# A change to a kernel

A Trainium2 kernel in Tile. Each change is traced through the code before it is run; then its result is given, and at the end why.

## The inputs

From the reference program:

~~~python
D_MODEL = 2048
BATCH = 1
SEQ = 256
DEPTH = 1
HEAD_DIM = 128
MIX_WIDTH = D_MODEL
MOBA_WIDTH = MIX_WIDTH // 2
MOBA_HEADS = MOBA_WIDTH // HEAD_DIM
MOBA_BLOCK = 256
MOBA_TOPK = 3
MOBA_QCHUNK = 32
DIFF_WIDTH = MIX_WIDTH - MOBA_WIDTH
DIFF_V_DIM = 2 * HEAD_DIM
DIFF_HEADS = DIFF_WIDTH // DIFF_V_DIM
DIFF_QK_DIM = HEAD_DIM
DIFF_QK_WIDTH = DIFF_HEADS * 2 * DIFF_QK_DIM
DIFF_QBLOCK = 128
IN_SIZES = (MOBA_WIDTH, MOBA_WIDTH, MOBA_WIDTH, DIFF_QK_WIDTH, DIFF_QK_WIDTH, DIFF_WIDTH)
IN_WIDTH = sum(IN_SIZES)
N_GROUPS = 4
EXPERTS_PER_GROUP = 8
N_EXPERTS = N_GROUPS * EXPERTS_PER_GROUP
EXPERT_TOPK = 2
D_EXPERT = D_MODEL // 4
RMS_EPS = 1e-6
ALIBI_MAX_BIAS = 8.0
kernel_name = "hymba_moba_diffattn_hmoe"
_drawn_inputs = setup_inputs
def setup_inputs(seed: int = 0) -> dict:
    key = jax.random.key(seed)
    ks = jax.random.split(key, 20)
    f32 = jnp.float32
    nrm = lambda k, shape, s: jax.random.normal(k, shape, f32) * s
    L = DEPTH
    return {
        "x": jax.random.normal(ks[0], (BATCH, SEQ, D_MODEL), f32),
        "norm_mix_w": 1.0 + nrm(ks[1], (L, D_MODEL), 0.02),
        "w_in": nrm(ks[2], (L, D_MODEL, IN_WIDTH), D_MODEL ** -0.5),
        "lambda_q1": nrm(ks[3], (L, DIFF_QK_DIM), 0.1),
        "lambda_k1": nrm(ks[4], (L, DIFF_QK_DIM), 0.1),
        "lambda_q2": nrm(ks[5], (L, DIFF_QK_DIM), 0.1),
        "lambda_k2": nrm(ks[6], (L, DIFF_QK_DIM), 0.1),
        "diff_subln_w": 1.0 + nrm(ks[7], (L, DIFF_V_DIM), 0.02),
        "w_out": nrm(ks[8], (L, MIX_WIDTH, D_MODEL), MIX_WIDTH ** -0.5),
        "norm_ffn_w": 1.0 + nrm(ks[9], (L, D_MODEL), 0.02),
        "w_router_group": nrm(ks[10], (L, D_MODEL, N_GROUPS), D_MODEL ** -0.5),
        "b_router_group": nrm(ks[11], (L, N_GROUPS), 0.01),
        "w_router_expert": nrm(ks[12], (L, D_MODEL, N_EXPERTS), D_MODEL ** -0.5),
        "b_router_expert": nrm(ks[13], (L, N_EXPERTS), 0.01),
        "w_gate": nrm(ks[14], (L, N_EXPERTS, D_MODEL, D_EXPERT), D_MODEL ** -0.5),
        "w_up": nrm(ks[15], (L, N_EXPERTS, D_MODEL, D_EXPERT), D_MODEL ** -0.5),
        "w_down": nrm(ks[16], (L, N_EXPERTS, D_EXPERT, D_MODEL), D_EXPERT ** -0.5),
        "norm_final_w": 1.0 + nrm(ks[17], (D_MODEL,), 0.02),
    }
def setup_inputs(seed=0):
    import zlib
    import numpy as np
    out = dict(_drawn_inputs(seed))
    spreads = {}
    factors = {'b_router_group': 8.0,
     'b_router_expert': 11.331,
     'norm_final_w': 22.642,
     'diff_subln_w': 3.133,
     'norm_ffn_w': 3.766}
    for name, (base, spread) in spreads.items():
        noise = np.random.default_rng([zlib.crc32(name.encode()), seed]).standard_normal(out[name].shape)
        drawn = base * np.exp(spread * noise) if base else spread * noise
        out[name] = __import__('jax').numpy.asarray(drawn.astype(out[name].dtype))
    for name, factor in factors.items():
        out[name] = (out[name] * factor).astype(out[name].dtype)
    return out
~~~

## The kernel

This version passes the check below. Parts that the changes do not touch are left out, as marked.

~~~python
from contextlib import ExitStack
import concourse.bass as bass
import concourse.tile as tile
from concourse import mybir
from concourse.bass import ds
from concourse.masks import make_identity
from concourse._compat import with_exitstack
F32 = mybir.dt.float32
F32R = mybir.dt.float32r
BF16 = mybir.dt.bfloat16
I32 = mybir.dt.int32
AF = mybir.ActivationFunctionType
ALU = mybir.AluOpType
AX = mybir.AxisListType
PSUM = bass.MemoryType.PSUM
P = 128
T = 256
NTT = T // P
D = 2048
NK = D // P
W_IN = 6144
CH = 512
NDC = D // CH
EPS = 1e-6
LAMBDA_INIT = 0.8 - 0.6
QSCALE = P ** -0.5
MASK = -1e30
NE = 32
NGRP = 4
EPG = 8
F = 512
NF = F // P
C = 32
EB = 4
NITEM = 16
N_RING = 12
QA, KA, VA, QB, KB, VB = (i * 1024 for i in range(6))
def row_broadcast(src, offset, n):
    return bass.AP(tensor=src.tensor, offset=src.offset + offset, ap=[[0, P], [1, n]])
@with_exitstack
def hybrid_trunk_kernel(ctx: ExitStack, tc: tile.TileContext, x, norm_mix_w, w_in, lambda_q1, lambda_k1,
                        lambda_q2, lambda_k2, diff_subln_w, w_out, norm_ffn_w, w_router_group,
                        b_router_group, w_router_expert, b_router_expert, w_gate, w_up, w_down,
                        norm_final_w, out):
    nc = tc.nc
    x, out, w_in, w_out = x[0], out[0], w_in[0], w_out[0]
    w_gate, w_up, w_down = w_gate[0], w_up[0], w_down[0]
    const = ctx.enter_context(tc.tile_pool(name="const", bufs=1))
    big = ctx.enter_context(tc.tile_pool(name="big", bufs=1))
    work = ctx.enter_context(tc.tile_pool(name="work", bufs=2))
    psum = ctx.enter_context(tc.tile_pool(name="psum", bufs=4, space=PSUM))
    uid = [0]
    def nm(s):
        uid[0] += 1
        return f"{s}_{uid[0]}"
    def ps(tag, shape):
        return psum.tile(shape, F32, tag=tag, name=nm("ps" + tag), bufs=4)
    def wt(tag, shape, dtype=F32, bufs=2):
        return work.tile(shape, dtype, tag=tag, name=nm(tag), bufs=bufs)
    def ring(shape, dtype=F32):
        return big.tile(shape, dtype, tag="ring", name=nm("ring"), bufs=N_RING)
    def ct(shape, name, dtype=F32):
        return const.tile(shape, dtype, name=name)
    def rsqrt(dst, v, tag):
        n = list(dst.shape)
        t = wt(tag, n, bufs=1)
        nc.vector.tensor_scalar(dst.bitcast(I32), v.bitcast(I32), -0.5, 1597463007.0, op0=ALU.mult, op1=ALU.add)
        for _ in range(3):
            nc.vector.tensor_mul(t, dst, dst)
            nc.vector.tensor_mul(t, t, v)
            nc.vector.tensor_scalar(t, t, -0.5, 1.5, op0=ALU.mult, op1=ALU.add)
            nc.vector.tensor_mul(dst, dst, t)
    xa = const.tile([P, NTT, D], F32, name="xa")
    x_v = x.rearrange("(a p) d -> p a d", p=P)
    def load_x(c):
        nc.sync.dma_start(xa[:, :, c * CH:(c + 1) * CH], x_v[:, :, c * CH:(c + 1) * CH])
    load_x(0)
    rows = wt("junk", [34, P], bufs=1)
    nc.scalar.dma_start(rows[0:16, :], norm_mix_w[0].rearrange("(k p) -> k p", p=P))
    nc.scalar.dma_start(rows[16:18, :], diff_subln_w[0].rearrange("(k p) -> k p", p=P))
    nc.scalar.dma_start(rows[18:34, :], norm_ffn_w[0].rearrange("(k p) -> k p", p=P))
    ident = ct([P, P], "ident")
    make_identity(nc, ident)
    cols = ct([P, 34], "cols")
    pc = ps("B", [P, 34])
    nc.tensor.transpose(pc, rows, ident[0:34, 0:34])
    nc.vector.tensor_copy(cols, pc)
    nmix, nsub, nffn = cols[:, 0:16], cols[:, 16:18], cols[:, 18:34]
    xh = [ring([P, 8, T], F32R) for _ in range(2)]
    xl = [ring([P, 8, T], F32R) for _ in range(2)]
    ssx = ct([P, NTT, NDC], "ssx")
    def x_chunk(c):
        for kp in range(2 * c, 2 * c + 2):
            pt = ps("B", [P, 2, T])
            for k in range(2):
                kt = 2 * kp + k
                for t in range(NTT):
                    nc.tensor.transpose(pt[:, k, t * P:(t + 1) * P], xa[:, t, kt * P:(kt + 1) * P], ident)
            for k in range(2):
                kt = 2 * kp + k
                h, l = xh[kt // 8][:, kt % 8, :], xl[kt // 8][:, kt % 8, :]
                nc.scalar.activation(h, pt[:, k, :], AF.Copy, scale=nmix[:, kt:kt + 1])
                nc.vector.scalar_tensor_tensor(l, pt[:, k, :], nmix[:, kt:kt + 1], h.bitcast(F32),
                                               op0=ALU.mult, op1=ALU.subtract)
    def x_stats(c):
        for t in range(NTT):
            junk = wt("junk", [P, CH], bufs=1)
            nc.scalar.activation(junk, xa[:, t, c * CH:(c + 1) * CH], AF.Square,
                                 accum_out=ssx[:, t, c:c + 1])
    def load_w(src, k0, c0, nk=4, parts=1):
        piece = ring([P, nk, CH])
        n = nk // parts
        for i in range(parts):
            nc.sync.dma_start(piece[:, i * n:(i + 1) * n, :],
                              src[(k0 + i * n) * P:(k0 + (i + 1) * n) * P, c0:c0 + CH]
                              .rearrange("(k p) c -> p k c", p=P))
        return piece
    def product(pts, lh, ll, piece, first, last):
        for kp in range(2):
            whl = wt("w8", [P, 2, 2, CH], F32R)
            wh, wl = whl[:, 0], whl[:, 1]
            w = piece[:, 2 * kp:2 * kp + 2, :]
            nc.scalar.activation(wh, w, AF.Copy)
            nc.vector.tensor_tensor(wl, w, wh.bitcast(F32), op=ALU.subtract)
            for k in range(2):
                kt = 2 * kp + k
                st, sp = first and kt == 0, last and kt == 3
                for t in range(NTT):
                    nc.tensor.matmul(pts[t], lh(kt, t), wh[:, k, :], start=st, stop=False)
                    nc.tensor.matmul(pts[t], lh(kt, t), wl[:, k, :], start=False, stop=False)
                    nc.tensor.matmul(pts[t], ll(kt, t), wh[:, k, :], start=False, stop=sp)
    def x_lhs(tiles, q):
        return lambda kt, t: tiles[(4 * q + kt) // 8][:, (4 * q + kt) % 8, t * P:(t + 1) * P]
    rstd = ct([P, NTT], "rstd")
    rstdq = ct([P, NTT], "rstdq")
    def make_rstd():
        v = wt("var", [P, NTT], bufs=1)
        nc.vector.tensor_reduce(v, ssx, axis=AX.X, op=ALU.add)
        nc.vector.tensor_scalar(v, v, 1.0 / D, EPS, op0=ALU.mult, op1=ALU.add)
        rsqrt(rstd, v, "rsq_a")
        nc.vector.tensor_scalar(rstdq, rstd, QSCALE, None, op0=ALU.mult)
    def project(col0, dst, scale, first=False):
        pts = [ps("A", [P, CH]) for _ in range(NTT)]
        for q in range(4):
            if first and q > 0:
                load_x(q)
            piece = load_w(w_in, 4 * q, col0, parts=2 if first and q == 0 else 1)
            if first:
                x_chunk(q)
            product(pts, x_lhs(xh, q), x_lhs(xl, q), piece, q == 0, q == 3)
        if first:
            for q in range(4):
                x_stats(q)
            make_rstd()
        for t in range(NTT):
            nc.scalar.activation(dst[:, t, :], pts[t], AF.Copy, scale=scale[:, t:t + 1])
    dist = ct([P, 3 * P], "dist")
    lam = ct([P, 1], "lam")
    def attention_consts():
        nc.gpsimd.iota(dist[:, 0:P], pattern=[[1, P]], base=0, channel_multiplier=-1,
                       allow_small_or_imprecise_dtypes=True)
        nc.gpsimd.iota(dist[:, P:3 * P], pattern=[[1, T]], base=-P, channel_multiplier=-1,
                       allow_small_or_imprecise_dtypes=True)
        nc.gpsimd.affine_select(dist[:, 0:P], dist[:, 0:P], pattern=[[-1, P]], compare_op=ALU.is_ge,
                                fill=MASK, base=0, channel_multiplier=1)
        nc.gpsimd.affine_select(dist[:, P:3 * P], dist[:, P:3 * P], pattern=[[-1, T]], compare_op=ALU.is_ge,
                                fill=MASK, base=P, channel_multiplier=1)
        lv = wt("junk", [P, 4, P], bufs=1)
        for i, v in enumerate((lambda_q1, lambda_q2, lambda_k1, lambda_k2)):
            nc.scalar.dma_start(lv[:, i, :], row_broadcast(v, 0, P))
        nc.vector.tensor_mul(lv[:, 0:2, :], lv[:, 0:2, :], lv[:, 2:4, :])
        ls = wt("lams", [P, 2], bufs=1)
        nc.vector.tensor_reduce(ls, lv[:, 0:2, :], axis=AX.X, op=ALU.add)
        nc.scalar.activation(ls, ls, AF.Exp)
        nc.vector.tensor_sub(lam, ls[:, 0:1], ls[:, 1:2])
        nc.vector.tensor_scalar(lam, lam, LAMBDA_INIT, None, op0=ALU.add)
    QT = (slice(0, P), slice(P, 3 * P))
    def bias_of(slope):
        b = wt("bias", [P, 3 * P])
        nc.gpsimd.tensor_scalar(b, dist, slope, None, op0=ALU.mult)
        return b
    def softmax(qk, c0, bias):
        pt = ps("B", [P, 2, T])
        for i in range(2):
# ... lines 185 to 188 left out
        sc = ps("B", [P, 3 * P])
# ... lines 190 to 192 left out
        mx = wt("smax", [P, NTT], bufs=4)
# ... lines 194 to 203 left out
    def transposed(pr):
        pt = ps("B", [P, 3, P])
        for i in range(3):
            nc.tensor.transpose(pt[:, i, :], pr[:, i * P:(i + 1) * P], ident)
        aT = wt("aT", [P, 3, P])
        nc.scalar.activation(aT, pt, AF.Copy)
        return aT
    def moba_head(qk, v, j, slope, mx, ft):
        pr, rs = softmax(qk, j * P, bias_of(slope))
        for t in range(NTT):
            nc.vector.tensor_scalar(pr[:, QT[t]], pr[:, QT[t]], rs[:, t:t + 1], None, op0=ALU.mult)
        aT = transposed(pr)
        po = ps("B", [P, T])
        nc.tensor.matmul(po, v[:, 0, j * P:(j + 1) * P], aT[:, 0:2, :].rearrange("p a t -> p (a t)"),
                         start=True, stop=False)
        nc.tensor.matmul(po[:, P:T], v[:, 1, j * P:(j + 1) * P], aT[:, 2, :], start=False, stop=True)
        nc.scalar.activation(mx[:, 0, ft, :], po, AF.Copy)
        nc.vector.tensor_tensor(mx[:, 1, ft, :], po, mx[:, 0, ft, :].bitcast(F32), op=ALU.subtract)
    def diff_head(qk, v, j, slope, mx, ft):
        bias = bias_of(slope)
        p1, r1 = softmax(qk, 2 * j * P, bias)
# ... lines 225 to 232 left out
        po = ps("B", [P, NTT, 2 * P])
# ... lines 234 to 247 left out
        pt = ps("B", [P, 2, T])
# ... lines 249 to 256 left out
    def projections(cq, ck, cv, first=False):
        qk = big.tile([P, 2, NTT, CH], F32, tag="qk", name=nm("qk"), bufs=2)
        v = big.tile([P, NTT, CH], F32, tag="v", name=nm("v"), bufs=2)
        project(cq, qk[:, 0], rstdq, first)
        project(ck, qk[:, 1], rstd)
        project(cv, v, rstd)
        return qk, v
    def attention(kind, half, qk, v):
        mx = big.tile([P, 2, 4, T], F32R, tag="mx", name=nm("mx"), bufs=3)
        if kind == "diff":
            for j in range(2):
                diff_head(qk, v, j, 2.0 ** (-2 * (2 * half + j + 1)), mx, 2 * j)
        else:
            for j in range(4):
                moba_head(qk, v, j, 2.0 ** (-(4 * half + j + 1)), mx, j)
        return mx
    def out_product(mx, ft0, done=None):
        for dc in range(NDC):
            pts = [ps("A", [P, CH]) for _ in range(NTT)]
            piece = load_w(w_out, ft0, dc * CH)
            product(pts, lambda kt, t: mx[:, 0, kt, t * P:(t + 1) * P],
                    lambda kt, t: mx[:, 1, kt, t * P:(t + 1) * P], piece, True, True)
            for t in range(NTT):
                xs = xa[:, t, dc * CH:(dc + 1) * CH]
                nc.vector.tensor_add(xs, xs, pts[t])
            if done is not None:
                done(dc)
    wrs = ct([P, NK, 36], "wrs")
    bias36 = ct([P, 36], "bias36")
    nfp = ct([P, NK], "nfp")
    iota1 = ct([P, P], "iota1")
    desc8 = ct([P, NE], "desc8")
    desc4 = ct([P, NGRP], "desc4")
    sel36 = ct([P, 36], "sel36")
    before = ct([P, P], "before", BF16)
    ones = ct([P, P], "ones", BF16)
    upto = ct([NE, NE], "upto")
    def router_consts():
        nc.gpsimd.dma_start(wrs[:, :, 0:4], w_router_group[0].rearrange("(k p) g -> p k g", p=P))
        nc.gpsimd.dma_start(wrs[:, :, 4:36], w_router_expert[0].rearrange("(k p) g -> p k g", p=P))
        nc.vector.tensor_tensor(wrs, wrs, nffn[:, :, None].to_broadcast([P, NK, 36]), op=ALU.mult)
        nc.gpsimd.dma_start(bias36[:, 0:4], row_broadcast(b_router_group, 0, 4))
        nc.gpsimd.dma_start(bias36[:, 4:36], row_broadcast(b_router_expert, 0, NE))
        nc.gpsimd.dma_start(nfp, norm_ffn_w[0].rearrange("(p k) -> p k", k=NK))
        kw = dict(allow_small_or_imprecise_dtypes=True)
        nc.gpsimd.iota(iota1, pattern=[[1, P]], base=1, channel_multiplier=0, **kw)
        nc.gpsimd.iota(desc8, pattern=[[0, NGRP], [-1, EPG]], base=EPG, channel_multiplier=0, **kw)
        nc.gpsimd.iota(desc4, pattern=[[-1, NGRP]], base=NGRP, channel_multiplier=0, **kw)
        nc.vector.tensor_add(sel36, ident[:, 0:36], ident[:, 64:100])
        nc.vector.memset(ones, 1.0)
        nc.gpsimd.affine_select(before, ones, pattern=[[1, P]], compare_op=ALU.is_gt, fill=0.0,
                                base=0, channel_multiplier=-1)
        ones_f = wt("ones_f", [NE, NE], bufs=1)
        nc.vector.memset(ones_f, 1.0)
        nc.gpsimd.affine_select(upto, ones_f, pattern=[[1, NE]], compare_op=ALU.is_ge, fill=0.0,
                                base=0, channel_multiplier=-1)
    ss2 = ct([P, NTT, NDC], "ss2")
    pl = [None]
    def router_chunk(dc):
        if dc == 0:
            pl[0] = ps("B", [P, T])
        for kp in range(2 * dc, 2 * dc + 2):
            pt = ps("B", [P, 2, T])
# ... lines 320 to 333 left out
    rstd2 = ct([P, NTT], "rstd2")
    hp = []
    comb = ct([P, NTT, NGRP, EPG], "comb")
    mask = ct([P, NTT, NGRP, EPG], "mask", BF16)
    posm = ct([P, NTT, NE], "posm")
    def bc(ap, shape):
        while len(ap.shape) < len(shape):
            ap = ap[..., None]
        return ap.to_broadcast(shape)
    def route():
        v = wt("var", [P, NTT], bufs=1)
        nc.vector.tensor_reduce(v, ss2, axis=AX.X, op=ALU.add)
        nc.vector.tensor_scalar(v, v, 1.0 / D, EPS, op0=ALU.mult, op1=ALU.add)
        rsqrt(rstd2, v, "rsq_a")
        lgT = wt("qkT", [P, T])
        nc.vector.memset(lgT, 0.0)
        for k in range(2):
            nc.vector.tensor_copy(lgT[64 * k:64 * k + 36, :], pl[0][64 * k:64 * k + 36, :])
        for t in range(NTT):
            h = big.tile([P, NK, P], F32, tag="mx", name=nm("hp"), bufs=3)
            nc.scalar.activation(h, xa[:, t, :].rearrange("t (p k) -> t k p", k=NK), AF.Copy,
                                 scale=rstd2[:, t:t + 1])
            hp.append(h)
        pg = ps("B", [P, NTT, 36])
        for t in range(NTT):
            nc.tensor.matmul(pg[:, t, :], lgT[:, t * P:(t + 1) * P], sel36, start=True, stop=True)
        lg = wt("lg", [P, NTT, 36], bufs=1)
        for t in range(NTT):
            nc.vector.scalar_tensor_tensor(lg[:, t, :], pg[:, t, :], rstd2[:, t:t + 1], bias36,
                                           op0=ALU.mult, op1=ALU.add)
        S4, S8 = [P, NTT, NGRP], [P, NTT, NGRP, EPG]
        def r4(name):
            return wt("r_" + name, S4, bufs=1)
        def r8(name):
            return wt("r_" + name, S8, bufs=1)
        d8 = desc8[:, None, :].to_broadcast([P, NTT, NE])
        def flat(ap):
            return ap.rearrange("p a g e -> p a (g e)")
        ex = wt("r_ex", [P, NTT, 2, NGRP], bufs=1)
        el = lg[:, :, 4:36].rearrange("p a (g e) -> p a g e", e=EPG)
        m1 = r4("m1")
        nc.vector.tensor_reduce(m1, el, axis=AX.X, op=ALU.max)
        es = r8("es")
        nc.vector.tensor_tensor(es, el, bc(m1, S8), op=ALU.subtract)
        oh1 = r8("oh1")
        nc.vector.scalar_tensor_tensor(flat(oh1), flat(es), 0.0, d8, op0=ALU.is_equal, op1=ALU.mult)
        q1 = r4("q1")
        nc.vector.tensor_reduce(q1, oh1, axis=AX.X, op=ALU.max)
        nc.vector.tensor_tensor(oh1, oh1, bc(q1, S8), op=ALU.is_equal)
        nc.vector.scalar_tensor_tensor(flat(es), flat(oh1), MASK, flat(es), op0=ALU.mult, op1=ALU.add)
        m2 = ex[:, :, 1, :]
        nc.vector.tensor_reduce(m2, es, axis=AX.X, op=ALU.max)
# ... lines 386 to 389 left out
        oh2 = r8("oh2")
        nc.vector.tensor_tensor(oh2, es, bc(m2, S8), op=ALU.is_equal)
        nc.vector.tensor_tensor(flat(oh2), flat(oh2), d8, op=ALU.mult)
        nc.vector.tensor_reduce(q1, oh2, axis=AX.X, op=ALU.max)
        nc.vector.tensor_tensor(oh2, oh2, bc(q1, S8), op=ALU.is_equal)
        ohg = r4("ohg")
        nc.vector.scalar_tensor_tensor(ohg, gs, 0.0, desc4[:, None, :].to_broadcast(S4),
                                       op0=ALU.is_equal, op1=ALU.mult)
        nc.vector.tensor_reduce(gm, ohg, axis=AX.X, op=ALU.max)
        nc.vector.tensor_tensor(ohg, ohg, bc(gm, S4), op=ALU.is_equal)
        both = r8("both")
        nc.vector.tensor_add(both, oh1, oh2)
        nc.vector.tensor_tensor(mask, both, bc(ohg, S8), op=ALU.mult)
        pp = ps("B", [P, NTT, NE])
        m_of = [mask[:, t].rearrange("p g e -> p (g e)") for t in range(NTT)]
        nc.tensor.matmul(pp[:, 0, :], before, m_of[0], start=True, stop=True)
        nc.tensor.matmul(pp[:, 1, :], ones, m_of[0], start=True, stop=False)
        nc.tensor.matmul(pp[:, 1, :], before, m_of[1], start=False, stop=True)
        nc.vector.scalar_tensor_tensor(posm, pp, 1.0, mask.rearrange("p a g e -> p a (g e)"),
                                       op0=ALU.add, op1=ALU.mult)
        nc.scalar.activation(ex, ex, AF.Exp)
        gsum = wt("r_gsum", [P, NTT], bufs=1)
        nc.vector.tensor_reduce(gsum, ex[:, :, 0, :], axis=AX.X, op=ALU.add)
        w1, w2 = r4("w1"), r4("w2")
        nc.vector.tensor_scalar(w1, ex[:, :, 1, :], 1.0, None, op0=ALU.add)
        nc.vector.tensor_tensor(w1, w1, bc(gsum, S4), op=ALU.mult)
        nc.vector.reciprocal(w1, w1)
        nc.vector.tensor_mul(w1, w1, ohg)
        nc.vector.tensor_mul(w2, w1, ex[:, :, 1, :])
        nc.vector.tensor_tensor(comb, oh1, bc(w1, S8), op=ALU.mult)
        nc.vector.tensor_tensor(oh2, oh2, bc(w2, S8), op=ALU.mult)
# ... lines 421 to 424 left out
    def overflow_table():
        pcn = ps("B", [NE, 1])
        for t in range(NTT):
            nc.tensor.matmul(pcn, mask[:, t].rearrange("p g e -> p (g e)"), ones[:, 0:1],
                             start=t == 0, stop=t == NTT - 1)
        n = wt("o_n", [NE, 1], bufs=1)
        nc.vector.tensor_copy(n, pcn)
        ext = wt("o_ext", [NE, 2], bufs=1)
        nc.vector.tensor_scalar(ext[:, 0:1], n, float(C), None, op0=ALU.is_gt)
        nc.vector.tensor_scalar(ext[:, 1:2], n, float(C + P), None, op0=ALU.is_gt)
        nc.vector.tensor_add(n, ext[:, 0:1], ext[:, 1:2])
        rhs = wt("o_rhs", [NE, 2, NE], bufs=1)
        nc.vector.tensor_copy(rhs[:, 0, :], upto)
        nc.vector.tensor_copy(rhs[:, 1, :], ident[0:NE, 0:NE])
        lhs = wt("bias", [NE, P])
        nc.vector.tensor_copy(lhs, n.to_broadcast([NE, P]))
        po = ps("B", [P, 2, NE])
        nc.tensor.matmul(po, lhs, rhs, start=True, stop=True)
        cum = wt("o_cum", [P, 2, NE], bufs=1)
        nc.vector.tensor_copy(cum, po)
        S = [P, NITEM, NE]
        idx = iota1[:, 0:NITEM]
        hit = wt("junk", S, bufs=1)
        nc.vector.tensor_tensor(hit, cum[:, 0:1, :].to_broadcast(S), bc(idx, S), op=ALU.is_lt)
        fe = wt("o_fe", [P, NITEM], bufs=1)
        nc.vector.tensor_reduce(fe, hit, axis=AX.X, op=ALU.add)
        nc.vector.tensor_scalar(fe, fe, float(NE - 1), None, op0=ALU.min)
        nc.vector.tensor_copy(item_e, fe[0:1, :])
        nc.vector.tensor_copy(nitem, cum[0:1, 0, NE - 1:NE])
        nc.vector.tensor_tensor(hit, hit, cum[:, 1:2, :].to_broadcast(S), op=ALU.mult)
        nc.vector.tensor_reduce(fe, hit, axis=AX.X, op=ALU.add)
        nc.vector.tensor_sub(fe, idx, fe)
        nc.vector.tensor_scalar(item_r, fe, -float(P), float(P - C), op0=ALU.mult, op1=ALU.add)
    def gather(sel):
        hT = big.tile([P, NK, P], F32, tag="qk", name=nm("hT"), bufs=2)
        for g in range(4):
            pt = ps("B", [P, 4, P])
            for k in range(4):
                for t in range(NTT):
                    nc.tensor.matmul(pt[:, k, :], hp[t][:, 4 * g + k, :], sel[:, t, :],
                                     start=t == 0, stop=t == NTT - 1)
            nc.vector.tensor_tensor(hT[:, 4 * g:4 * g + 4, :], pt, bc(nfp[:, 4 * g:4 * g + 4], [P, 4, P]),
                                    op=ALU.mult)
        return hT
    def scatter_matrix(sel, weight, wshape):
        sw = wt("prob", [P, NTT, P], bufs=3)
        nc.vector.tensor_tensor(sw.rearrange("p a (j s) -> p a j s", j=wshape[2]),
                                sel.rearrange("p a (j s) -> p a j s", j=wshape[2]), weight, op=ALU.mult)
        pt = ps("B", [P, T])
        for t in range(NTT):
            nc.tensor.transpose(pt[:, t * P:(t + 1) * P], sw[:, t, :], ident)
        swT = wt("aT", [P, T])
        nc.scalar.activation(swT, pt, AF.Copy)
        return swT
    def scatter(swT, y):
        for t in range(NTT):
            for dc in range(NDC):
                po = ps("A", [P, CH])
                nc.tensor.matmul(po, swT[:, t * P:(t + 1) * P], y[:, dc * CH:(dc + 1) * CH],
                                 start=True, stop=True)
                xs = xa[:, t, dc * CH:(dc + 1) * CH]
                nc.vector.tensor_add(xs, xs, po)
    def silu_mul(a, u, shape):
        e = wt("bias", shape)
        nc.scalar.activation(e, a, AF.Exp, scale=-1.0)
        nc.vector.tensor_scalar(e, e, 1.0, None, op0=ALU.add)
        nc.vector.reciprocal(e, e)
        act = wt("ob", shape)
        nc.vector.tensor_tensor(act, e, a, op=ALU.mult)
        nc.vector.tensor_tensor(act, act, u, op=ALU.mult)
        return act
    def gu_view(w, e):
        return w[e].rearrange("(p k) f -> p k f", k=NK)
    def d_view(e):
        return w_down[e].rearrange("(f p) d -> p f d", p=P)
    def load_expert(e):
        g, u = [], []
        for i in range(4):
            for lst, w in ((g, w_gate), (u, w_up)):
                piece = ring([P, 4, F])
                nc.sync.dma_start(piece, gu_view(w, e)[:, 4 * i:4 * i + 4, :])
                lst.append(piece)
        d = []
        for f in range(NF):
            piece = ring([P, D])
            nc.sync.dma_start(piece, d_view(e)[:, f, :])
            d.append(piece)
        return g, u, d
    def expert(hT, j, weights, y):
        g, u, d = weights
        H = F // 2
        pgu = ps("B", [P, H])
        for k in range(NK):
            for i, w in enumerate((g, u)):
                for h in range(2):
                    q = 32 * (2 * i + h)
                    nc.tensor.matmul(pgu[q:q + C, :], hT[:, k, j * C:(j + 1) * C],
                                     w[k // 4][:, k % 4, h * H:(h + 1) * H], start=k == 0, stop=k == NK - 1)
        gu = wt("qkT", [P, H])
        nc.scalar.activation(gu, pgu, AF.Copy)
        pt = ps("B", [P, 2, 4, C])
        for c in range(2):
            nc.tensor.transpose(pt[:, c], gu[:, c * P:(c + 1) * P], ident)
        act = silu_mul(pt[:, :, 0:2, :], pt[:, :, 2:4, :], [P, 2, 2, C])
        py = ps("B", [P, CH])
        for f in range(NF):
            for dc in range(NDC):
                nc.tensor.matmul(py[32 * dc:32 * dc + C, :], act[:, f % 2, f // 2, :],
                                 d[f][:, dc * CH:(dc + 1) * CH], start=f == 0, stop=f == NF - 1)
        for dc in range(NDC):
            dst = y[j * C:(j + 1) * C, dc * CH:(dc + 1) * CH]
            if dc % 2:
                nc.vector.tensor_copy(dst, py[32 * dc:32 * dc + C, :])
            else:
                nc.scalar.activation(dst, py[32 * dc:32 * dc + C, :], AF.Copy)
    def select(first_e):
        sel = wt("prob", [P, NTT, P], bufs=3)
        shape = [P, NTT, EB, C]
        nc.vector.tensor_tensor(sel.rearrange("p a (j s) -> p a j s", j=EB),
                                iota1[:, None, None, 0:C].to_broadcast(shape),
                                bc(posm[:, :, first_e:first_e + EB], shape), op=ALU.is_equal)
        return sel
    comb_f = comb.rearrange("p a g e -> p a (g e)")
    def expert_group(first_e, weights):
        shape = [P, NTT, EB, C]
        sel = select(first_e)
        hT = gather(sel)
        swT = scatter_matrix(sel, bc(comb_f[:, :, first_e:first_e + EB], shape), shape)
        y = wt("w8", [P, D])
        for j in range(EB):
            expert(hT, j, weights(first_e + j), y)
        scatter(swT, y)
    def overflow_item(i):
        e = nc.values_load(item_e[0:1, ds(i, 1)], min_val=0, max_val=NE - 1)
        pos = wt("o_pos", [P, NTT, 1], bufs=1)
        cw = wt("o_cw", [P, NTT, 1], bufs=1)
        sh = wt("o_sh", [P, 1], bufs=1)
        nc.vector.tensor_copy(pos, posm[:, :, ds(e, 1)])
        nc.vector.tensor_copy(cw, comb_f[:, :, ds(e, 1)])
        nc.vector.tensor_copy(sh, item_r[:, ds(i, 1)])
        nc.vector.tensor_scalar(pos, pos, sh, None, op0=ALU.add)
        sel = wt("prob", [P, NTT, P], bufs=3)
        shape = [P, NTT, 1, P]
        nc.vector.tensor_tensor(sel, iota1[:, None, :].to_broadcast([P, NTT, P]),
                                pos.to_broadcast([P, NTT, P]), op=ALU.is_equal)
        hT = gather(sel)
        swT = scatter_matrix(sel, bc(cw, shape), shape)
        pa, pu = ps("A", [P, F]), ps("A", [P, F])
        for q in range(4):
            for pt, w in ((pa, w_gate), (pu, w_up)):
                piece = ring([P, 4, F])
                nc.sync.dma_start(piece, w[ds(e, 1)].rearrange("o (p k) f -> p (o k) f", k=NK)[:, 4 * q:4 * q + 4, :])
                for k in range(4):
                    kt = 4 * q + k
                    nc.tensor.matmul(pt, hT[:, kt, :], piece[:, k, :], start=kt == 0, stop=kt == NK - 1)
        acts = []
        for pt in (pa, pu):
            s = big.tile([P, F], F32, tag="v", name=nm("s"), bufs=2)
            nc.scalar.activation(s, pt, AF.Copy)
            acts.append(s)
        pts = [ps("A", [P, NF, P]) for _ in range(2)]
        for s, pt in zip(acts, pts):
            for f in range(NF):
                nc.tensor.transpose(pt[:, f, :], s[:, f * P:(f + 1) * P], ident)
        sg = acts[0].rearrange("p (f s) -> p f s", f=NF)
        act = acts[1].rearrange("p (f s) -> p f s", f=NF)
        nc.scalar.activation(sg, pts[0], AF.Exp, scale=-1.0)
        nc.vector.tensor_scalar(sg, sg, 1.0, None, op0=ALU.add)
        nc.vector.reciprocal(sg, sg)
        nc.vector.tensor_tensor(act, sg, pts[0], op=ALU.mult)
        nc.vector.tensor_tensor(act, act, pts[1], op=ALU.mult)
        py = [ps("A", [P, CH]) for _ in range(NDC)]
        for f in range(NF):
            piece = ring([P, D])
            nc.sync.dma_start(piece, w_down[ds(e, 1)].rearrange("o (f p) d -> p (o f) d", p=P)[:, f, :])
            for dc in range(NDC):
                nc.tensor.matmul(py[dc], act[:, f, :], piece[:, dc * CH:(dc + 1) * CH],
                                 start=f == 0, stop=f == NF - 1)
        y = wt("w8", [P, D])
        for dc in range(NDC):
            nc.scalar.activation(y[:, dc * CH:(dc + 1) * CH], py[dc], AF.Copy)
        scatter(swT, y)
    ssf = ct([P, NTT, NDC], "ssf")
    def final_norm(wfin):
        for t in range(NTT):
            for dc in range(NDC):
                junk = wt("junk", [P, CH], bufs=1)
                nc.scalar.activation(junk, xa[:, t, dc * CH:(dc + 1) * CH], AF.Square,
                                     accum_out=ssf[:, t, dc:dc + 1])
            v = wt("varf", [P, 1])
            nc.vector.tensor_reduce(v, ssf[:, t, :], axis=AX.X, op=ALU.add)
            nc.vector.tensor_scalar(v, v, 1.0 / D, EPS, op0=ALU.mult, op1=ALU.add)
            r = wt("rstdf", [P, 1])
            rsqrt(r, v, "rsq_f")
            for dc in range(NDC):
                s = slice(dc * CH, (dc + 1) * CH)
                nc.vector.scalar_tensor_tensor(xa[:, t, s], xa[:, t, s], r, wfin[:, s],
                                               op0=ALU.mult, op1=ALU.mult)
                nc.sync.dma_start(out[t * P:(t + 1) * P, s], xa[:, t, s])
    qkv = projections(QB, KB, VB, first=True)
    attention_consts()
    router_consts()
    mx0 = attention("diff", 0, *qkv)
    qkv = projections(QB + CH, KB + CH, VB + CH)
    mx1 = attention("diff", 1, *qkv)
    out_product(mx0, 8)
    qkv = projections(QA, KA, VA)
    mx2 = attention("moba", 0, *qkv)
    out_product(mx1, 12)
    qkv = projections(QA + CH, KA + CH, VA + CH)
    mx3 = attention("moba", 1, *qkv)
    out_product(mx2, 0)
    out_product(mx3, 4, router_chunk)
    route()
    overflow_table()
    for e in range(0, NE - EB, EB):
        expert_group(e, load_expert)
    wfin = big.tile([P, D], F32, tag="mx", name="wfin", bufs=3)
    nc.gpsimd.dma_start(wfin, row_broadcast(norm_final_w, 0, D))
    expert_group(NE - EB, load_expert)
    n = nc.values_load(nitem, min_val=0, max_val=NITEM)
    with tc.For_i(0, n, 1) as i:
        overflow_item(i)
    final_norm(wfin)
_INS = ['x', 'norm_mix_w', 'w_in', 'lambda_q1', 'lambda_k1', 'lambda_q2', 'lambda_k2', 'diff_subln_w', 'w_out',
        'norm_ffn_w', 'w_router_group', 'b_router_group', 'w_router_expert', 'b_router_expert', 'w_gate', 'w_up',
        'w_down', 'norm_final_w']
_OUTS = [((1, 256, 2048), 'float32')]
def kernel(**inputs):
    import numpy as _np
    import concourse.bacc as _bacc
    import concourse.tile as _tile
    from concourse import mybir as _mybir
# ... lines 658 to 660 left out
    for name in _INS:
        a = _np.ascontiguousarray(inputs[name])
        arrays[f"in_{name}_dram"] = a
        args.append(nc.dram_tensor(f"in_{name}_dram", a.shape, _mybir.dt.from_np(a.dtype), kind="ExternalInput").ap())
    for i, (shape, dtype) in enumerate(_OUTS):
        dt = _mybir.dt.from_np(_np.dtype(dtype))
        args.append(nc.dram_tensor(f"out_{i}_dram", shape, dt, kind="ExternalOutput").ap())
    with _tile.TileContext(nc) as tc:
        hybrid_trunk_kernel(tc, *args)
    r = _run(nc, [arrays], core_ids=[0])
    got = tuple(r.results[0][f"out_{i}_dram"] for i in range(len(_OUTS)))
    return got[0]
~~~

## The check

Each version is built for the chip and then run in the instruction-level simulator with its race detector on. The run must end, and the outputs must be finite and agree with the reference within bounds. A version can fail by a data race, a semaphore race, a deadlock, NaN or inf, wrong values, a read of memory that it has not written, or a refusal by the build. The simulator fills memory that was never written with NaN and refuses most reads of bytes that still belong to an earlier tile. Tile gives a tile its slot at its first write; tiles of one tag take their slots in the order in which the code first writes them, while other ready work may be reordered; a deadlock over slots is found when the kernel is built. The race detector takes semaphore waits and drains, with what follows from them, as order. Queue order serves between TensorE's matmuls and transposes, except in the row-tile case below; on another engine it does not order a compute instruction's write after an earlier compute instruction's read, whatever the distance. It also counts as data races, when nothing orders them, two engines on one PSUM bank and 32-partition quadrant, reads included; two matmuls from different row tiles of one tiling mode into one bank and quadrant; and two Pool instructions in which different Q7 cores both read or both write the same 16 partitions, the cores being counted from each operand's start partition. A wait on an engine's compute instruction covers its earlier compute instructions. Most reads of SBUF or PSUM bytes last written under another tensor's name are refused, padding included.

## Change 1, to the kernel above

~~~diff
--- before.py
+++ after.py
@@ -33,7 +33,7 @@
 C = 32
 EB = 4
 NITEM = 16
-N_RING = 12
+N_RING = 13
 QA, KA, VA, QB, KB, VB = (i * 1024 for i in range(6))
 def row_broadcast(src, offset, n):
     return bass.AP(tensor=src.tensor, offset=src.offset + offset, ap=[[0, P], [1, n]])
@@ -70,22 +70,31 @@
             nc.vector.tensor_mul(t, t, v)
             nc.vector.tensor_scalar(t, t, -0.5, 1.5, op0=ALU.mult, op1=ALU.add)
             nc.vector.tensor_mul(dst, dst, t)
+    def load(dst, src):
+        tc.keep_in_program_order(nc.sync.dma_start(dst, src))
     xa = const.tile([P, NTT, D], F32, name="xa")
     x_v = x.rearrange("(a p) d -> p a d", p=P)
     def load_x(c):
-        nc.sync.dma_start(xa[:, :, c * CH:(c + 1) * CH], x_v[:, :, c * CH:(c + 1) * CH])
+        load(xa[:, :, c * CH:(c + 1) * CH], x_v[:, :, c * CH:(c + 1) * CH])
     load_x(0)
-    rows = wt("junk", [34, P], bufs=1)
-    nc.scalar.dma_start(rows[0:16, :], norm_mix_w[0].rearrange("(k p) -> k p", p=P))
-    nc.scalar.dma_start(rows[16:18, :], diff_subln_w[0].rearrange("(k p) -> k p", p=P))
-    nc.scalar.dma_start(rows[18:34, :], norm_ffn_w[0].rearrange("(k p) -> k p", p=P))
     ident = ct([P, P], "ident")
     make_identity(nc, ident)
-    cols = ct([P, 34], "cols")
-    pc = ps("B", [P, 34])
-    nc.tensor.transpose(pc, rows, ident[0:34, 0:34])
-    nc.vector.tensor_copy(cols, pc)
-    nmix, nsub, nffn = cols[:, 0:16], cols[:, 16:18], cols[:, 18:34]
+    ones_r = ct([P, P], "ones_r")
+    nc.vector.memset(ones_r, 1.0)
+    cols = ct([P, 2, 22], "cols")
+    def columns(i, vectors):
+        n = sum(v.shape[1] for v in vectors) // P
+        rows = wt("junk", [n, P], bufs=1)
+        r = 0
+        for v in vectors:
+            k = v.shape[1] // P
+            nc.scalar.dma_start(rows[r:r + k, :], v[0].rearrange("(k p) -> k p", p=P))
+            r += k
+        pc = ps("B", [P, n])
+        nc.tensor.transpose(pc, rows, ident[0:n, 0:n])
+        nc.vector.tensor_copy(cols[:, i, 0:n], pc)
+    columns(0, [norm_mix_w])
+    nmix, nffn, nsub = cols[:, 0, 0:16], cols[:, 1, 0:16], cols[:, 1, 16:18]
     xh = [ring([P, 8, T], F32R) for _ in range(2)]
     xl = [ring([P, 8, T], F32R) for _ in range(2)]
     ssx = ct([P, NTT, NDC], "ssx")
@@ -105,15 +114,15 @@
     def x_stats(c):
         for t in range(NTT):
             junk = wt("junk", [P, CH], bufs=1)
-            nc.scalar.activation(junk, xa[:, t, c * CH:(c + 1) * CH], AF.Square,
-                                 accum_out=ssx[:, t, c:c + 1])
+            tc.keep_in_program_order(
+                nc.scalar.activation(junk, xa[:, t, c * CH:(c + 1) * CH], AF.Square,
+                                     accum_out=ssx[:, t, c:c + 1]))
     def load_w(src, k0, c0, nk=4, parts=1):
         piece = ring([P, nk, CH])
         n = nk // parts
         for i in range(parts):
-            nc.sync.dma_start(piece[:, i * n:(i + 1) * n, :],
-                              src[(k0 + i * n) * P:(k0 + (i + 1) * n) * P, c0:c0 + CH]
-                              .rearrange("(k p) c -> p k c", p=P))
+            load(piece[:, i * n:(i + 1) * n, :],
+                 src[(k0 + i * n) * P:(k0 + (i + 1) * n) * P, c0:c0 + CH].rearrange("(k p) c -> p k c", p=P))
         return piece
     def product(pts, lh, ll, piece, first, last):
         for kp in range(2):
@@ -165,13 +174,13 @@
                                 fill=MASK, base=0, channel_multiplier=1)
         nc.gpsimd.affine_select(dist[:, P:3 * P], dist[:, P:3 * P], pattern=[[-1, T]], compare_op=ALU.is_ge,
                                 fill=MASK, base=P, channel_multiplier=1)
-        lv = wt("junk", [P, 4, P], bufs=1)
-        for i, v in enumerate((lambda_q1, lambda_q2, lambda_k1, lambda_k2)):
-            nc.scalar.dma_start(lv[:, i, :], row_broadcast(v, 0, P))
-        nc.vector.tensor_mul(lv[:, 0:2, :], lv[:, 0:2, :], lv[:, 2:4, :])
+        columns(1, [norm_ffn_w, diff_subln_w, lambda_q1, lambda_q2, lambda_k1, lambda_k2])
+        lv = wt("lamv", [P, 2], bufs=1)
+        nc.vector.tensor_mul(lv, cols[:, 1, 18:20], cols[:, 1, 20:22])
+        pv = ps("B", [P, 2])
+        nc.tensor.matmul(pv, ones_r, lv, start=True, stop=True)
         ls = wt("lams", [P, 2], bufs=1)
-        nc.vector.tensor_reduce(ls, lv[:, 0:2, :], axis=AX.X, op=ALU.add)
-        nc.scalar.activation(ls, ls, AF.Exp)
+        nc.scalar.activation(ls, pv, AF.Exp)
         nc.vector.tensor_sub(lam, ls[:, 0:1], ls[:, 1:2])
         nc.vector.tensor_scalar(lam, lam, LAMBDA_INIT, None, op0=ALU.add)
     QT = (slice(0, P), slice(P, 3 * P))
@@ -262,7 +271,7 @@
         project(cv, v, rstd)
         return qk, v
     def attention(kind, half, qk, v):
-        mx = big.tile([P, 2, 4, T], F32R, tag="mx", name=nm("mx"), bufs=3)
+        mx = big.tile([P, 2, 4, T], F32R, tag="mx", name=nm("mx"), bufs=2)
         if kind == "diff":
             for j in range(2):
                 diff_head(qk, v, j, 2.0 ** (-2 * (2 * half + j + 1)), mx, 2 * j)
@@ -292,12 +301,12 @@
     ones = ct([P, P], "ones", BF16)
     upto = ct([NE, NE], "upto")
     def router_consts():
-        nc.gpsimd.dma_start(wrs[:, :, 0:4], w_router_group[0].rearrange("(k p) g -> p k g", p=P))
-        nc.gpsimd.dma_start(wrs[:, :, 4:36], w_router_expert[0].rearrange("(k p) g -> p k g", p=P))
-        nc.vector.tensor_tensor(wrs, wrs, nffn[:, :, None].to_broadcast([P, NK, 36]), op=ALU.mult)
-        nc.gpsimd.dma_start(bias36[:, 0:4], row_broadcast(b_router_group, 0, 4))
-        nc.gpsimd.dma_start(bias36[:, 4:36], row_broadcast(b_router_expert, 0, NE))
-        nc.gpsimd.dma_start(nfp, norm_ffn_w[0].rearrange("(p k) -> p k", k=NK))
+        load(wrs[:, :, 0:4], w_router_group[0].rearrange("(k p) g -> p k g", p=P))
+        load(wrs[:, :, 4:36], w_router_expert[0].rearrange("(k p) g -> p k g", p=P))
+        nc.gpsimd.tensor_tensor(wrs, wrs, nffn[:, :, None].to_broadcast([P, NK, 36]), op=ALU.mult)
+        load(bias36[:, 0:4], row_broadcast(b_router_group, 0, 4))
+        load(bias36[:, 4:36], row_broadcast(b_router_expert, 0, NE))
+        load(nfp, norm_ffn_w[0].rearrange("(p k) -> p k", k=NK))
         kw = dict(allow_small_or_imprecise_dtypes=True)
         nc.gpsimd.iota(iota1, pattern=[[1, P]], base=1, channel_multiplier=0, **kw)
         nc.gpsimd.iota(desc8, pattern=[[0, NGRP], [-1, EPG]], base=EPG, channel_multiplier=0, **kw)
@@ -350,10 +359,12 @@
         for k in range(2):
             nc.vector.tensor_copy(lgT[64 * k:64 * k + 36, :], pl[0][64 * k:64 * k + 36, :])
         for t in range(NTT):
-            h = big.tile([P, NK, P], F32, tag="mx", name=nm("hp"), bufs=3)
-            nc.scalar.activation(h, xa[:, t, :].rearrange("t (p k) -> t k p", k=NK), AF.Copy,
-                                 scale=rstd2[:, t:t + 1])
-            hp.append(h)
+            hp.append(big.tile([P, NK, P], F32, tag="mx", name=nm("hp"), bufs=2))
+        for g in range(4):
+            for t in range(NTT):
+                nc.scalar.activation(hp[t][:, 4 * g:4 * g + 4, :],
+                                     xa[:, t, :].rearrange("t (p k) -> t k p", k=NK)[:, 4 * g:4 * g + 4, :],
+                                     AF.Copy, scale=rstd2[:, t:t + 1])
         pg = ps("B", [P, NTT, 36])
         for t in range(NTT):
             nc.tensor.matmul(pg[:, t, :], lgT[:, t * P:(t + 1) * P], sel36, start=True, stop=True)
@@ -407,6 +418,11 @@
         nc.tensor.matmul(pp[:, 1, :], before, m_of[1], start=False, stop=True)
         nc.vector.scalar_tensor_tensor(posm, pp, 1.0, mask.rearrange("p a g e -> p a (g e)"),
                                        op0=ALU.add, op1=ALU.mult)
+        return ex, oh1, oh2, ohg
+    def route_weights(ex, oh1, oh2, ohg):
+        S4, S8 = [P, NTT, NGRP], [P, NTT, NGRP, EPG]
+        def r4(name):
+            return wt("r_" + name, S4, bufs=1)
         nc.scalar.activation(ex, ex, AF.Exp)
         gsum = wt("r_gsum", [P, NTT], bufs=1)
         nc.vector.tensor_reduce(gsum, ex[:, :, 0, :], axis=AX.X, op=ALU.add)
@@ -457,7 +473,7 @@
         nc.vector.tensor_scalar(item_r, fe, -float(P), float(P - C), op0=ALU.mult, op1=ALU.add)
     def gather(sel):
         hT = big.tile([P, NK, P], F32, tag="qk", name=nm("hT"), bufs=2)
-        for g in range(4):
+        def quarter(g):
             pt = ps("B", [P, 4, P])
             for k in range(4):
                 for t in range(NTT):
@@ -465,7 +481,7 @@
                                      start=t == 0, stop=t == NTT - 1)
             nc.vector.tensor_tensor(hT[:, 4 * g:4 * g + 4, :], pt, bc(nfp[:, 4 * g:4 * g + 4], [P, 4, P]),
                                     op=ALU.mult)
-        return hT
+        return hT, quarter
     def scatter_matrix(sel, weight, wshape):
         sw = wt("prob", [P, NTT, P], bufs=3)
         nc.vector.tensor_tensor(sw.rearrange("p a (j s) -> p a j s", j=wshape[2]),
@@ -497,24 +513,28 @@
         return w[e].rearrange("(p k) f -> p k f", k=NK)
     def d_view(e):
         return w_down[e].rearrange("(f p) d -> p f d", p=P)
-    def load_expert(e):
-        g, u = [], []
+    def load_expert(e, n_now=12):
+        parts, todo = ([], [], []), []
+        def one(lst, src, shape):
+            piece = ring(shape)
+            load(piece, src)
+            lst.append(piece)
         for i in range(4):
-            for lst, w in ((g, w_gate), (u, w_up)):
-                piece = ring([P, 4, F])
-                nc.sync.dma_start(piece, gu_view(w, e)[:, 4 * i:4 * i + 4, :])
-                lst.append(piece)
-        d = []
+            for lst, w in ((parts[0], w_gate), (parts[1], w_up)):
+                todo.append((lst, gu_view(w, e)[:, 4 * i:4 * i + 4, :], [P, 4, F]))
         for f in range(NF):
-            piece = ring([P, D])
-            nc.sync.dma_start(piece, d_view(e)[:, f, :])
-            d.append(piece)
-        return g, u, d
-    def expert(hT, j, weights, y):
-        g, u, d = weights
+            todo.append((parts[2], d_view(e)[:, f, :], [P, D]))
+        for t in todo[:n_now]:
+            one(*t)
+        rest = todo[n_now:]
+        return parts if not rest else (*parts, lambda: [one(*t) for t in rest])
+    def expert_act(hT, j, weights, quarter=None):
+        g, u = weights[:2]
         H = F // 2
         pgu = ps("B", [P, H])
         for k in range(NK):
+            if quarter is not None and k % 4 == 0:
+                quarter(k // 4)
             for i, w in enumerate((g, u)):
                 for h in range(2):
                     q = 32 * (2 * i + h)
@@ -525,12 +545,18 @@
         pt = ps("B", [P, 2, 4, C])
         for c in range(2):
             nc.tensor.transpose(pt[:, c], gu[:, c * P:(c + 1) * P], ident)
-        act = silu_mul(pt[:, :, 0:2, :], pt[:, :, 2:4, :], [P, 2, 2, C])
+        return silu_mul(pt[:, :, 0:2, :], pt[:, :, 2:4, :], [P, 2, 2, C])
+    def expert_down(act, weights):
+        if len(weights) > 3:
+            weights[3]()
+        d = weights[2]
         py = ps("B", [P, CH])
         for f in range(NF):
             for dc in range(NDC):
                 nc.tensor.matmul(py[32 * dc:32 * dc + C, :], act[:, f % 2, f // 2, :],
                                  d[f][:, dc * CH:(dc + 1) * CH], start=f == 0, stop=f == NF - 1)
+        return py
+    def place(py, j, y):
         for dc in range(NDC):
             dst = y[j * C:(j + 1) * C, dc * CH:(dc + 1) * CH]
             if dc % 2:
@@ -545,14 +571,20 @@
                                 bc(posm[:, :, first_e:first_e + EB], shape), op=ALU.is_equal)
         return sel
     comb_f = comb.rearrange("p a g e -> p a (g e)")
-    def expert_group(first_e, weights):
+    def expert_group(first_e, loaded, after_first=None, last=False):
         shape = [P, NTT, EB, C]
         sel = select(first_e)
-        hT = gather(sel)
-        swT = scatter_matrix(sel, bc(comb_f[:, :, first_e:first_e + EB], shape), shape)
+        hT, quarter = gather(sel)
         y = wt("w8", [P, D])
+        swT = None
         for j in range(EB):
-            expert(hT, j, weights(first_e + j), y)
+            w = loaded.pop(first_e + j, None) or load_expert(first_e + j)
+            act = expert_act(hT, j, w, quarter if j == 0 else None)
+            if j == 0:
+                if after_first is not None:
+                    after_first()
+                swT = scatter_matrix(sel, bc(comb_f[:, :, first_e:first_e + EB], shape), shape)
+            place(expert_down(act, w), j, y)
         scatter(swT, y)
     def overflow_item(i):
         e = nc.values_load(item_e[0:1, ds(i, 1)], min_val=0, max_val=NE - 1)
@@ -567,13 +599,15 @@
         shape = [P, NTT, 1, P]
         nc.vector.tensor_tensor(sel, iota1[:, None, :].to_broadcast([P, NTT, P]),
                                 pos.to_broadcast([P, NTT, P]), op=ALU.is_equal)
-        hT = gather(sel)
+        hT, quarter = gather(sel)
+        for g in range(4):
+            quarter(g)
         swT = scatter_matrix(sel, bc(cw, shape), shape)
         pa, pu = ps("A", [P, F]), ps("A", [P, F])
         for q in range(4):
             for pt, w in ((pa, w_gate), (pu, w_up)):
                 piece = ring([P, 4, F])
-                nc.sync.dma_start(piece, w[ds(e, 1)].rearrange("o (p k) f -> p (o k) f", k=NK)[:, 4 * q:4 * q + 4, :])
+                load(piece, w[ds(e, 1)].rearrange("o (p k) f -> p (o k) f", k=NK)[:, 4 * q:4 * q + 4, :])
                 for k in range(4):
                     kt = 4 * q + k
                     nc.tensor.matmul(pt, hT[:, kt, :], piece[:, k, :], start=kt == 0, stop=kt == NK - 1)
@@ -596,7 +630,7 @@
         py = [ps("A", [P, CH]) for _ in range(NDC)]
         for f in range(NF):
             piece = ring([P, D])
-            nc.sync.dma_start(piece, w_down[ds(e, 1)].rearrange("o (f p) d -> p (o f) d", p=P)[:, f, :])
+            load(piece, w_down[ds(e, 1)].rearrange("o (f p) d -> p (o f) d", p=P)[:, f, :])
             for dc in range(NDC):
                 nc.tensor.matmul(py[dc], act[:, f, :], piece[:, dc * CH:(dc + 1) * CH],
                                  start=f == 0, stop=f == NF - 1)
@@ -618,7 +652,7 @@
             rsqrt(r, v, "rsq_f")
             for dc in range(NDC):
                 s = slice(dc * CH, (dc + 1) * CH)
-                nc.vector.scalar_tensor_tensor(xa[:, t, s], xa[:, t, s], r, wfin[:, s],
+                nc.vector.scalar_tensor_tensor(xa[:, t, s], xa[:, t, s], r, wfin[dc // 2][:, (dc % 2) * CH:(dc % 2 + 1) * CH],
                                                op0=ALU.mult, op1=ALU.mult)
                 nc.sync.dma_start(out[t * P:(t + 1) * P, s], xa[:, t, s])
     qkv = projections(QB, KB, VB, first=True)
@@ -635,16 +669,21 @@
     mx3 = attention("moba", 1, *qkv)
     out_product(mx2, 0)
     out_product(mx3, 4, router_chunk)
-    route()
-    overflow_table()
-    for e in range(0, NE - EB, EB):
-        expert_group(e, load_expert)
-    wfin = big.tile([P, D], F32, tag="mx", name="wfin", bufs=3)
-    nc.gpsimd.dma_start(wfin, row_broadcast(norm_final_w, 0, D))
-    expert_group(NE - EB, load_expert)
+    routed = route()
+    def after_first():
+        route_weights(*routed)
+        overflow_table()
+    expert_group(0, {}, after_first)
+    for e in range(EB, NE - EB, EB):
+        expert_group(e, {})
+    ahead = {NE - EB: load_expert(NE - EB, N_RING - 2)}
     n = nc.values_load(nitem, min_val=0, max_val=NITEM)
     with tc.For_i(0, n, 1) as i:
         overflow_item(i)
+    wfin = [big.tile([P, D // 2], F32, tag="v", name=nm("wfin"), bufs=2) for _ in range(2)]
+    for i in range(2):
+        nc.gpsimd.dma_start(wfin[i], row_broadcast(norm_final_w, i * (D // 2), D // 2))
+    expert_group(NE - EB, ahead, last=True)
     final_norm(wfin)
 _INS = ['x', 'norm_mix_w', 'w_in', 'lambda_q1', 'lambda_k1', 'lambda_q2', 'lambda_k2', 'diff_subln_w', 'w_out',
         'norm_ffn_w', 'w_router_group', 'b_router_group', 'w_router_expert', 'b_router_expert', 'w_gate', 'w_up',
~~~

### Trace

1. Hunks, in order.
- `N_RING` 12→13: tag "ring", 8 KiB slots.
- `load` wraps SP DMAs in `keep_in_program_order`; new `ones_r`; `cols` becomes [P,2,22]; `columns` uses "junk" and PSUM "B".
- `x_stats` activations and `load_w` DMAs are kept in program order.
- `attention_consts`: `columns(1, ...)`, "lamv", matmul into `pv` ("B").
- "mx" bufs 3→2.
- `router_consts`: five DMAs move from Pool to SP; the `wrs` multiply moves from DVE to Pool.
- `route`: `hp` is written in quarters.
- `route_weights` is split off.
- `gather` returns `quarter`.
- `load_expert` gets `n_now`; `expert` is split into act, down and place.
- `expert_group` is reordered, with `after_first`.
- `overflow_item` calls four quarters and uses `load`.
- `final_norm` reads two `wfin` halves.
- Main: 11 pieces of expert 28 load before the loop; `wfin` (tag "v") and group 28 come after it.

2. Is `cols` written before each read? `columns(0)` has n = 2048/128 = 16 and writes `cols[:,0,0:16]`, which is `nmix`, ahead of `x_chunk`. `columns(1)` has n = 16+2+1+1+1+1 = 22, the tile's width. Columns 0:16 are ffn, 16:18 subln, 18 q1, 19 q2, 20 k1, 21 k2, which matches `nffn` and `nsub`. `attention_consts()` is called before `router_consts()` and before the first `attention("diff", ...)`, so both names are filled in time. `cols[:,0,16:22]` is never written, and no printed slice names it.

3. Lambda. `lv` = (q1·k1, q2·k2) per partition. `matmul(pv, ones_r, lv)` is [128,128]ᵀ×[128,2] in fp32 with `start=True`, so every partition gets both dot products. `ones_r` is set by `memset(ones_r, 1.0)`. `pv` has one reader, the ACT `Exp`, so no second reading engine meets that bank. `lam` = exp(q1·k1) − exp(q2·k2) + init, the former value.

4. "junk", one slot. First writes run: `rows` (columns 0), eight `x_stats` tiles, `rows` (columns 1), eight `router_chunk` tiles, later `hit`, then eight `final_norm` tiles. Each tile's last reader is traced before the next tile's first write: the transpose frees `rows`, and each Square frees its own tile. No cycle forms.

5. Do two "mx" slots suffice? mx0 and mx1 take both. mx2 needs mx0 free, and `out_product(mx0, 8)` is traced before `attention("moba", 0)`. mx3 needs mx1 free, and `out_product(mx1, 12)` precedes it. hp[0] and hp[1] need mx2 and mx3, whose products both precede `route()`. `wfin` has left the tag, so at most two tiles are live. The loop g = 0..3, t = 0..1 writes k = 0..15 of both `hp` tiles, hp[0] first.

6. Router constants on SP. All five copies are fp32 to fp32, so none needs the cast that the Trainium skill, "DMA: Bandwidth & Descriptors", ties to GpSimd. `wrs[:, :, 0:4]` has 128×16 = 2048 runs, 128 per engine, far below the 65,535 limit. The broadcast sources repeat on the source side only, which that page allows. The Pool `tensor_tensor` has `wrs` and `nffn` in SBUF, both starting at partition 0. Its Pool neighbours (`iota`, `affine_select`) also start at partition 0, so each Q7 core keeps its own 16 partitions.

7. Are `comb` and the overflow table ready? In group 0, j = 0: `expert_act`, then `after_first()` writes `comb`, `item_e`, `item_r` and `nitem`, then `scatter_matrix` reads `comb_f`. Of what the routing writes, `select` needs only `posm`, written in `route`. `ex`, `oh1`, `oh2` and `ohg` have their own one-slot tags and nothing reallocates them in between. The tail of `route_weights` and parts of diff_head, kernel, route, router_chunk and softmax are left out.

8. PSUM "B", four slots, at j = 0. k = 0: `quarter(0)` writes `pt`, DVE evacuates it into `hT[:,0:4]`, then `pgu` opens with `start=k == 0` in its four quadrants. k = 4, 8, 12: a new `pt` is written while `pgu` is live. Does that `start=True` clear the bits of `pgu`? The Trainium skill, "PSUM — Partial Sum Buffer", limits the clear to the bank that holds the output, and the two live tiles lie in different banks. `hT[:, k]` is read only after `quarter(k // 4)`. Then come the silu `pt`, `pcn`, `po`, the scatter `pt` and `py`, each with its readers traced before the next tile. Two live tiles are the most required.

9. Work tags in the reordered group. "bias": `e` is finished once `act` is formed, then `lhs` takes a slot of two. "ob": `act` lives across `after_first` until `expert_down`, one of two slots. "prob": `sel` and `sw`, two of three. "w8": `y` is first written in `place`.

10. Ring across the loop. Experts 0..27 take 12 of 13 slots each, and the next expert's pieces follow as matmuls release them. `load_expert(28, 11)` loads g0,u0..g3,u3 and d0..d2, and holds 11 slots until after the loop. 13 − 11 = 2 remain. The loop body makes 8 + 4 pieces, each read by four matmuls traced directly after its load, so one slot would carry it and two overlap. After the loop, `weights[3]()` loads d3 into a free slot and appends it to the same list that `d = weights[2]` names, before `d[3]` is read at f = 3. Experts 29..31 go through `load_expert` as usual. With n = 0 the body is skipped, and nothing after it reads a tile of the body.

11. Program order on SP. Every kept load waits only on a slot whose readers are traced earlier, by steps 4, 5 and 10, so the trace order is itself a feasible schedule. The Trainium skill does not say how `keep_in_program_order` treats a loop boundary; the verdict does not lean on it.

12. Moving the loop ahead of group 28. Both add into `xa` and gather from `hp`, which was formed before any scatter, so only the order of the additions changes. `final_norm` follows both. `wfin` halves are [P,1024] fp32, 4096 B, the size of `v` [P,2,512]. The loop's two `s` tiles are done before them. dc = 0..3 reads `wfin[0][0:512]`, `wfin[0][512:1024]`, `wfin[1][0:512]` and `wfin[1][512:1024]`, which are columns 0..2047.

13. SBUF. Ring +8192 B and "mx" −8192 B cancel. `ones_r` adds 512 B, `cols` 40 B and "lamv" 8 B, about 0.6 KiB with padding. The large tags give 16 + 104 + 16 + 8 + 16 + 16 = 176 KiB. The full total cannot be formed, since tiles of softmax and diff_head are left out.

14. Weighing. No step reaches a certain fault. Three possible ones remain, in the order met: a refusal for space from the 0.6 KiB growth, a build deadlock over the ring, and trouble with the 11 DMAs issued before the loop and read after it. The riskiest new access is the ring held across `For_i`. It is closed by `load_expert(NE - EB, N_RING - 2)`, which leaves two slots for a body that needs one at a time. The version is expected to pass.

Verdict before the run: it passes the check (chance of passing: 62 in 100).

### Result

The version deadlocked.

~~~text
DeadlockException: Deadlock detected!
Tile ring_1168_7327 (needed by I-7242, BassTileLoopBlock from kernel.py::681) is waiting for a slot of tag 'ring' of pool 'big' (bufs=13); only 11 of that tag's slots are held (by ring_1143_7206, ring_1144_7208, ring_1145_7210, ring_1146_7212, ring_1147_7214, ring_1148_7216, ring_1149_7218, ring_1150_7220, ring_1151_7222, ring_1152_7224, ring_1153_7226), but this control-flow block can't start until as many are free as its body uses.
If the tiles on a line above must be live at the same time, raise bufs= for their tag or give some of them another tag.
  line 707, in kernel: with _tile.TileContext(nc) as tc:
~~~

## Trying a fix

The message says that `BassTileLoopBlock` waits for slots of tag 'ring': of 13, 11 are held, and the block cannot start until as many are free as its body uses. The holders are the g, u and d0 to d2 pieces from `load_expert(NE - EB, N_RING - 2)`. Their readers are traced after the loop and need group 28's `hT`, a "qk" tile first written after the loop's own `hT`, so none is released first, and 2 remain. `overflow_item` makes 8 + 4 = 12 ring tiles. The message prints no number for the body's use, but it must exceed 2, although one slot could carry the pieces in turn. The advance load set this off. One repair keeps held pieces and body off one tag. Loading fewer would not do: `expert_act` reads all eight g and u pieces before the deferred load runs. No other body tag is held across the loop in the printed lines.

~~~diff
--- before.py
+++ after.py
@@ -58,6 +58,6 @@
     def wt(tag, shape, dtype=F32, bufs=2):
         return work.tile(shape, dtype, tag=tag, name=nm(tag), bufs=bufs)
-    def ring(shape, dtype=F32):
-        return big.tile(shape, dtype, tag="ring", name=nm("ring"), bufs=N_RING)
+    def ring(shape, dtype=F32, tag="ring", bufs=N_RING - 1):
+        return big.tile(shape, dtype, tag=tag, name=nm(tag), bufs=bufs)
     def ct(shape, name, dtype=F32):
         return const.tile(shape, dtype, name=name)
@@ -607,5 +607,5 @@
         for q in range(4):
             for pt, w in ((pa, w_gate), (pu, w_up)):
-                piece = ring([P, 4, F])
+                piece = ring([P, 4, F], tag="item", bufs=1)
                 load(piece, w[ds(e, 1)].rearrange("o (p k) f -> p (o k) f", k=NK)[:, 4 * q:4 * q + 4, :])
                 for k in range(4):
@@ -630,5 +630,5 @@
         py = [ps("A", [P, CH]) for _ in range(NDC)]
         for f in range(NF):
-            piece = ring([P, D])
+            piece = ring([P, D], tag="item", bufs=1)
             load(piece, w_down[ds(e, 1)].rearrange("o (f p) d -> p (o f) d", p=P)[:, f, :])
             for dc in range(NDC):
~~~

The body now takes its pieces from tag "item", whose single slot nothing holds before the loop, so the 11 held ring tiles no longer matter. Each "item" tile's four matmuls are traced before the next load, so one slot suffices. Twelve ring slots hold a whole expert, as before the change, and 12 + 1 slots keep the space total at 13. The remaining risk is a hidden fault: space for the small new constants, or a race over a left-out line. Chance of passing: 77 in 100.

The patched version passed the check.

The pass confirms that separating the body's pieces from the held ones cures the fault; the patched version was not run on a chip. Eight pieces would cover g and u and leave five slots, still fewer than the 12 ring tiles that the body makes; no run tried that count. Given up are the thirteenth slot outside the loop and, with `bufs=1`, the overlap of a body load with the previous piece's matmuls. "item" with two slots and a ring of 11 might keep that overlap in the same space, but no run tried it.

## Why change 1 failed

The rule comes from the message: a control-flow block cannot start until as many slots of a tag are free as its body uses for the tiles that it makes, so slots held by tiles made before the block whose readers have to wait until after it, and cannot be reordered ahead of it, can never count towards these. In the original kernel the same `ring` calls stood in the loop, but it followed the last `expert_group`. No ring tile had a reader after it, and all 12 slots could be freed.

On a chip. The build stops while the instructions are being ordered, so no program exists and nothing reaches a chip.

The trace in hindsight. Step 10 went wrong. It counted 11 held, 2 free and 8 + 4 body tiles correctly, then concluded "so one slot would carry it and two overlap". It judged the `For_i` body as if it were straight-line code, where a tile needs a slot only at its own first write. The printed code showed the risk: 12 `ring` calls in the body against 2 free slots, where the original entered the loop with 12 calls and 12 slots. The change is the first to keep this tag live across the loop.

Step 11 inherited the error: "the trace order is itself a feasible schedule" is false at loop entry. Step 14 named the ring deadlock, then closed it with "a body that needs one at a time".

Its other two suspicions were no fault. The patched version keeps the 11 loads ahead of the loop and passes. It also fits with 12 + 1 slots of 8 KiB, the same total as the ring of 13, and with all the small additions of step 13.

To carry over. When a change keeps tiles of a tag live across a `tc.For_i` or another control-flow block whose body also allocates that tag, compare `bufs` minus the held tiles with the number of tiles of that tag the whole body makes, not with the number live at one moment. The message gives no exact count, so this number is an upper bound on the slots that the body uses.
